# A change to a kernel

A Trainium2 kernel in raw Bass. Each change is traced through the code before it is run; then its result is given, and at the end why.

## The inputs

From the reference program:

~~~python
D_MODEL = 1024
BATCH = 1
SEQ = 256
DEPTH = 1
EPS = 1e-6
GDN_HEADS = 4
GDN_DK = 128
GDN_DV = 128
CONV_K = 4
CHUNK = 64
SWA_HEADS = 8
SWA_DH = 64
DILATED_BRANCHES = ((128, 1), (512, 4), (2048, 16))
SWA_BLOCK = 128
REL_BUCKETS = 32
REL_MAX_DIST = 2048
N_EXPERTS = 32
TOP_K = 4
D_FF = D_MODEL
SWIGLU_LIMIT = 7.0
SWIGLU_ALPHA = 1.702
MOE_BLOCK = 256
IN_WIDTHS = (GDN_HEADS * GDN_DK, GDN_HEADS * GDN_DK, GDN_HEADS * GDN_DV, GDN_HEADS * GDN_DV,
             GDN_HEADS, GDN_HEADS, SWA_HEADS * SWA_DH, SWA_HEADS * SWA_DH, SWA_HEADS * SWA_DH)
IN_DIM = sum(IN_WIDTHS)
CONV_DIM = 2 * GDN_HEADS * GDN_DK + GDN_HEADS * GDN_DV
MIX_WIDTH = GDN_HEADS * GDN_DV + SWA_HEADS * SWA_DH
kernel_name = 'hymba_gdn_dilated_swa_moe'
_drawn_inputs = setup_inputs
def setup_inputs(seed: int = 0) -> dict:
    key = jax.random.key(seed)
    ks = jax.random.split(key, 18)
    f32 = jnp.float32
    L = DEPTH
    nrm = jax.random.normal
    dt = jnp.exp(jax.random.uniform(ks[5], (L, GDN_HEADS), f32, math.log(1e-3), math.log(1e-1)))
    return {
        'x': nrm(ks[0], (BATCH, SEQ, D_MODEL), f32),
        'norm1_w': 1.0 + 0.05 * nrm(ks[1], (L, D_MODEL), f32),
        'w_in': nrm(ks[2], (L, D_MODEL, IN_DIM), f32) * D_MODEL ** -0.5,
        'conv_w': nrm(ks[3], (L, CONV_K, CONV_DIM), f32) * CONV_K ** -0.5,
        'a_log': jnp.log(jax.random.uniform(ks[4], (L, GDN_HEADS), f32, 1.0, 16.0)),
        'dt_bias': dt + jnp.log(-jnp.expm1(-dt)),
        'gdn_norm_w': 1.0 + 0.05 * nrm(ks[6], (L, GDN_DV), f32),
        'q_norm_w': 1.0 + 0.05 * nrm(ks[7], (L, SWA_DH), f32),
        'k_norm_w': 1.0 + 0.05 * nrm(ks[8], (L, SWA_DH), f32),
        'rel_bias': 0.5 * nrm(ks[9], (REL_BUCKETS, SWA_HEADS), f32),
        'w_out': nrm(ks[10], (L, MIX_WIDTH, D_MODEL), f32) * MIX_WIDTH ** -0.5,
        'norm2_w': 1.0 + 0.05 * nrm(ks[11], (L, D_MODEL), f32),
        'w_router': nrm(ks[12], (L, D_MODEL, N_EXPERTS), f32) * D_MODEL ** -0.5,
        'b_router': 0.01 * nrm(ks[13], (L, N_EXPERTS), f32),
        'w_gate_up': nrm(ks[14], (L, N_EXPERTS, D_MODEL, 2 * D_FF), f32) * D_MODEL ** -0.5,
        'b_gate_up': 0.01 * nrm(ks[15], (L, N_EXPERTS, 2 * D_FF), f32),
        'w_down': nrm(ks[16], (L, N_EXPERTS, D_FF, D_MODEL), f32) * D_FF ** -0.5,
        'b_down': 0.01 * nrm(ks[17], (L, N_EXPERTS, D_MODEL), f32),
    }
def setup_inputs(seed=0):
    import zlib
    import numpy as np
    out = dict(_drawn_inputs(seed))
    spreads = {}
    factors = {'k_norm_w': 4.171, 'b_gate_up': 8.0, 'b_down': 8.0}
    for name, (base, spread) in spreads.items():
        noise = np.random.default_rng([zlib.crc32(name.encode()), seed]).standard_normal(out[name].shape)
        drawn = base * np.exp(spread * noise) if base else spread * noise
        out[name] = __import__('jax').numpy.asarray(drawn.astype(out[name].dtype))
    for name, factor in factors.items():
        out[name] = (out[name] * factor).astype(out[name].dtype)
    return out
~~~

## The kernel

This version passes the check below. Parts that the changes do not touch are left out, as marked.

~~~python
import math
from contextlib import ExitStack
import concourse.bass as bass
import numpy as np
from concourse import mybir
ALU = mybir.AluOpType
ACT = mybir.ActivationFunctionType
AX_X = mybir.AxisListType.X
F32 = mybir.dt.float32
I32 = mybir.dt.int32
U32 = mybir.dt.uint32
P = 128
EPS = 1e-6
HG, DK = 4, 128
HS, DH = 8, 64
CONV_K = 4
BRANCHES = ((128, 1), (512, 4), (2048, 16))
REL_BUCKETS, REL_MAX_DIST = 32, 2048
N_EXP, TOP_K = 32, 4
LIMIT, ALPHA = 7.0, 1.702
FINE_BLOCKS = 10
LATE_BLOCKS, LAST_ORDER = 20, 24
END_PIECES = (0, 2, 4, 6, 7)
TABLE_BLOCK = 12
SLOTS = 64
MASKED = -1e30
FAR = 1e30
ABSENT = 1024.0
LOWEST = 3e38
# ... lines 30 to 42 left out
RING = [1, 0, *range(2, 12), "f0", "f1", "f2", "f3"]
LATE_UNITS = {12: 4, 13: 7, 14: 4}
def attention_order():
    text = ("z7 01 11 y8 02 z8 y9 12 z9 y10 13 03 14 z10 04 y11 05 n0 z11 06 f0 f1 15 f2 f3 y12 S0 z12 07 P0 S1 "
            "y13 z13 P1 08 T0 16 S2 09 O0 P2 17 T1 0A S3 O1 P3 0B y14 T2 0C 0M z14 1K s0 O2 S4 18 T3 P4 W0 O3 0N "
            "19 T4 0D 1A S5 O4 1B W1 P5 T5 X0 1C O5 1M X1 w0 1N W2 A0 H0 H1 1D R0 L0 W3 G0 M0 X2")
    names = {str(i): i for i in range(10)} | {"A": 10, "B": 11, "C": 12, "D": 13, "K": "K", "M": "M", "N": "N"}
    return [("gdn", int(w[0]), names[w[1]]) if w[0] in "01" else (w[0], int(w[1:]), None)
            for w in text.split()]
ORDER = attention_order()
PE_STAGES = {1, 2, 3, 4, 5, 6, 7, "K", 8, 9, 10, 11, 12, 13}
DVE_STAGES = PE_STAGES | {"M", "N"}
ACT_STAGES = {3, 4, 5, 7, 8, 9, "M", "N"}
# ... lines 56 to 59 left out
def stage_counts(stages):
    n, out = 0, {}
    for kind, t, s in ORDER:
        if kind == "gdn":
            n += s in stages
            out[t, s] = n
    return out
PE_DONE, DVE_DONE, ACT_DONE = (stage_counts(x) for x in (PE_STAGES, DVE_STAGES, ACT_STAGES))
GDN_SEQ = [(t, s) for kind, t, s in ORDER if kind == "gdn"]
def evacuated(user):
    return (RING + list(LATE_UNITS)).index(user) + 1
def z_bank(user):
    return LATE_UNITS[user] if user in LATE_UNITS else 5 + RING.index(user) % 3
class Tally:
    def __init__(self, eng, sem):
        self.eng, self.sem, self.n = eng, sem, 0
    def mark(self, ins):
        ins.then_inc(self.sem, 1)
        self.n += 1
    def step(self, ins):
        self.mark(ins)
        self.eng.wait_ge(self.sem, self.n)
def hybrid_layer(nc, x, norm1_w, w_in, conv_w, a_log, dt_bias, gdn_norm_w, q_norm_w, k_norm_w,
                 rel_bias, w_out, norm2_w, w_router, b_router, w_gate_up, b_gate_up, w_down,
                 b_down, dist_table, out):
    S, D = x.shape[1], x.shape[2]
    T = S // P
    KT = D // P
    C_GDN = 3 * HG * DK
    C_GATE, C_BA = C_GDN, C_GDN + HG * DK
    C_SWA = C_BA + 2 * HG
    MAXB = N_EXP + (S * TOP_K - N_EXP) // SLOTS + 1
    assert T == 2 and D == 1024 and w_in.shape[2] == C_SWA + 3 * HS * DH
    NB_MAX = MAXB - 1
    TW = S + P
    with ExitStack() as ctx:
        def sb(name, shape, dt=F32):
            return ctx.enter_context(nc.sbuf_tensor(name, shape, dt))
        def sem(name):
            return ctx.enter_context(nc.semaphore(name))
        SLOT = 2048
        ZPAD, ZSWA, MATS = 12 * (S + 4), 3 * T * 512, 6 * 512
        store = sb("store", [P, 4 * SLOT + ZPAD + ZSWA + MATS + 12 * SLOT])
        REST = 4 * SLOT + ZPAD + ZSWA + MATS
        END = REST + 8 * SLOT
        SIDE = END + 2 * SLOT
# ... lines 106 to 113 left out
        qkT = sb("qkT", [P, 2, HS // 2, S])
# ... lines 115 to 154 left out
        MAT = [dict(N=mats[:, 3 * t + 0], L=mats[:, 3 * t + 1], A=mats[:, 3 * t + 2],
                    D=zpm[:, 3 * t + 0], E=zpm[:, 3 * t + 1], F=zpm[:, 3 * t + 2],
                    G=a1m[:, 2 * t], H=a1m[:, 2 * t + 1], I=zswa[:, t], V=zswa[:, 2 + t])
# ... lines 158 to 164 left out
        pad, xgT, gt, up, sg, actT = (cv[:, m] for m in range(6))
# ... lines 166 to 171 left out
        SGT = qk[:, 1, 0:S]
        SEL = [qk[:, 1, S:S + P], rows_sel[:]]
        chosen = SEL
        oh_cur = qk[:, 1, S + T * SLOTS:S + T * SLOTS + SLOTS]
        SG = qk[:, 2, 0:T * 2 * SLOTS].rearrange("p (t s) -> p t s", t=T)
        RM = qk[:, 2, 256:256 + T * MAXB].rearrange("p (t b) -> p t b", t=T)
        GB = qk[:, 2, 256 + T * MAXB:256 + 2 * T * MAXB].rearrange("p (t b) -> p t b", t=T)
# ... lines 179 to 199 left out
        bank = [ctx.enter_context(nc.psum_tensor(f"bank{i}", [P, 512], F32)) for i in range(8)]
        swa_s = [bank[5], bank[6]]
        fd_dram = nc.dram_tensor("bias_by_distance", [HS, P, TW], F32, kind="Internal").ap()
# ... lines 203 to 225 left out
        l2_sq, l2_psum, l2_root, l2_done = sem("l2_sq"), sem("l2_psum"), sem("l2_root"), sem("l2_done")
        gdn_psum, gdn_dve, gdn_act = sem("gdn_psum"), sem("gdn_dve"), sem("gdn_act")
        s_psum, s_max, p_exp, p_ready, pt_psum, pt_ready, o_psum, o_ready = (
            sem(n) for n in ("s_psum", "s_max", "p_exp", "p_ready", "pt_psum", "pt_ready", "o_psum", "o_ready"))
        h_psum, h_ready, h_sq, h_rstd, hn_ready, hT_psum, hT_left, hT_right = (
            sem(n) for n in ("h_psum", "h_ready", "h_sq", "h_rstd", "hn_ready", "hT_psum", "hT_left", "hT_right"))
        lg_psum, lg_max, lg_exp, mask_ready, gates_ready, gT_psum, gT_ready = (
            sem(n) for n in ("lg_psum", "lg_max", "lg_exp", "mask_ready", "gates_ready", "gT_psum", "gT_ready"))
        cnt_psum, nb_ready, end_psum, rank_psum, rt_psum, rt_ready, tab_psum, tab_ready = (
            sem(n) for n in ("cnt_psum", "nb_ready", "end_psum", "rank_psum", "rt_psum", "rt_ready", "tab_psum",
                             "tab_ready"))
        w_used = sem("w_used")
        wgu_used, wdn_used = sem("wgu_used"), sem("wdn_used")
        g_min, sig_ready, act_ready, actT_psum, actT_ready = (
            sem(n) for n in ("g_min", "sig_ready", "act_ready", "actT_psum", "actT_ready"))
        nbl_psum, rmT_ready, gT_made = sem("nbl_psum"), sem("rmT_ready"), sem("gT_made")
        S_ready, SG_ready, oh_ready, SGT_psum, SGT_ready = (
            sem(n) for n in ("S_ready", "SG_ready", "oh_ready", "SGT_psum", "SGT_ready"))
        first_ready = sem("first_ready")
        xgT_psum, xgT_ready, y_ready, acc_done, out_ready = (
            sem(n) for n in ("xgT_psum", "xgT_ready", "y_ready", "acc_done", "out_ready"))
        counts_ready, off_psum, win_ready, pad_ready, chosen_ready, ch_psum, held, xs_ready = (
            sem(n) for n in ("counts_ready", "off_psum", "win_ready", "pad_ready", "chosen_ready", "ch_psum",
                             "held", "xs_ready"))
        up_step, out_left, out_right, st_right = (sem(n) for n in ("up_step", "out_left", "out_right", "st_right"))
        block = ctx.enter_context(nc.Block())
        win = w_in[0].rearrange("(k p) n -> p k n", p=P)
        PIECES = [512, 0, 1024, C_SWA, C_SWA + 512, C_SWA + 1024, C_GATE]
        CONV_AT = {1: 4, 2: 6, 3: 0, 4: 2, 5: 8, 6: 10}
        H_BANK, TURN_BANK, FIRST_BANK = [1, 0, 5, 6], [1, 0, 2, 3], [6, 2]
        L2_SQ = [sc[:, 0], sc[:, 1], a1m[:, 2], a1m[:, 3]]
        L2_BANK = [2, 3, 0, 1]
        def slot_at(slot, odd=0):
            if slot < 4:
                return slot * SLOT + odd * 4 * SLOT
            if slot < 8:
                return REST + (slot - 4) * SLOT + odd * 8 * SLOT
            return REST + (slot - 4) * SLOT
        def piece(j):
            at = slot_at(2 * (j % 4))
            return store[:, at:at + 2 * SLOT].rearrange("p (k n) -> p k n", n=512)
        def heads(ap, h=HG):
            return ap.rearrange("p (h n) -> p h n", h=h)
        def wide(cols, n):
            return cols.unsqueeze(2).to_broadcast([cols.shape[0], cols.shape[1], n])
        def each_head(mask):
            return mask.unsqueeze(1).to_broadcast([P, HG, P])
        def h_rows(t, k):
            return hn[:, t, k * P:(k + 1) * P]
        def expert_tile(e_ap, tile):
            if tile < 4:
                half, m = divmod(tile, 2)
                src = w_gate_up[0][e_ap, half * 4 * P:(half + 1) * 4 * P, :]
                return src.rearrange("a (p m i) n -> p m (a i n)", p=P, m=2)[:, m]
            half = tile - 4
            src = w_down[0][e_ap, half * 4 * P:(half + 1) * 4 * P, :]
            return src.rearrange("a (p c) n -> p (a c n)", p=P)
        def tile_dst(tile, odd=0):
            return store[:, bass.ds(slot_at(2 * tile, odd), 2 * SLOT)]
        def expert_half(e_ap, half):
            src = w_gate_up[0][e_ap, half * 4 * P:(half + 1) * 4 * P, :]
            return src.rearrange("a (p i) n -> p (a i n)", p=P)
        def half_dst(half, odd):
            return store[:, bass.ds(slot_at(4 * half, odd), 4 * SLOT)]
        side = tile_dst(3, 1)
        @block.sync
        def _(sp):
            sp.dma_start(hx[:, 0, :], x[0, 0:P, :]).then_inc(ld_x[0], 16)
            sp.dma_start(hx[:, 1, :], x[0, P:2 * P, :]).then_inc(ld_x[1], 16)
            c0 = PIECES[0]
            sp.dma_start(piece(0)[:, 0:4], win[:, 0:4, c0:c0 + 512]).then_inc(ld_first, 16)
            sp.dma_start(piece(0)[:, 4:], win[:, 4:, c0:c0 + 512]).then_inc(ld_win[0], 16)
            sp.dma_start(dtab, dist_table).then_inc(ld_rel, 16)
            sp.dma_start(cw_rows, conv_w[0].rearrange("i (c p) -> (i c) p", p=P)).then_inc(ld_rel, 16)
            for j, c0 in enumerate(PIECES):
                if j == 0:
                    continue
                if j >= 4:
                    sp.wait_ge(z_psum, 2 * (j - 4) + 3)
                sp.dma_start(piece(j), win[:, :, c0:c0 + 512]).then_inc(ld_win[j % 4], 16)
                if j == 3:
                    sp.wait_ge(dist_ready, 1)
# ... lines 308 to 331 left out
            for c in range(2):
                rows = slice(2 * N_EXP + N_EXP * c, 3 * N_EXP + N_EXP * c)
                sp.dma_start(bdn[rows, :], b_down[0][:, c * 512:(c + 1) * 512]).then_inc(ld_moe, 16)
            sp.wait_ge(pt_psum, 6)
            sp.wait_ge(gdn_dve, DVE_DONE[1, "N"])
# ... lines 337 to 344 left out
            def expert_of(b):
                return sp.value_load(nbl[0:1, bass.ds(b, 1)], min_val=0, max_val=N_EXP - 1)
            def load_down(m, e, off):
                for hf in range(2):
                    sp.wait_ge(wdn_used, 2 * m + (2 * off + hf - 1))
                    sp.dma_start(tile_dst(4 + hf), expert_tile(bass.ds(e, 1), 4 + hf)).then_inc(ld_tile[4 + hf], 16)
            def load_rows(m):
                for i in range(4):
                    sp.wait_ge(wgu_used, 4 * m + i - 3)
                    sp.wait_ge(ld_tile[i], 16 * m + 16)
                    sp.dma_start(tile_dst(i, (m + 1) % 2), expert_tile(slice(m + 1, m + 2), i)).then_inc(ld_tile[i], 16)
# ... lines 356 to 369 left out
            def load_block(m, e, e_next, down_at, whole, off=0, tiled=None):
                odd = sp.value_load(parity[0:1, bass.ds(m + (off + 1), 1)], min_val=0, max_val=1)
                for half in range(2):
# ... lines 373 to 380 left out
                    for i in (2 * half, 2 * half + 1):
                        sp.wait_ge(wgu_used, 4 * m + (4 * off + i - 3))
                        sp.wait_ge(ld_tile[i], 16 * tiled if tiled and i % 2 else 16 * m + (16 * off + 16))
                        sp.dma_start(tile_dst(i, odd), expert_tile(bass.ds(e_next, 1), i)).then_inc(ld_tile[i], 16)
                if down_at == 2:
                    load_down(m, e, off)
# ... lines 387 to 410 left out
            for i, f in enumerate(END_PIECES):
                half, last = f // 4, (END_PIECES + (KT,))[i + 1] - f
                c = slice(f % 4 * D, (f % 4 + last) * D)
                sp.dma_start(dst[half][:, c], src[half][:, c]).then_inc(ld_end[i], 16)
            for t in range(T):
                sp.wait_ge(out_left, t + 1)
# ... lines 417 to 468 left out
        def _(act):
# ... lines 470 to 492 left out
            for dst, src in small:
                act.dma_start(dst, src).then_inc(ld_small, 16)
            z = Tally(act, z_evac)
            def evac(u):
                act.wait_ge(z_psum, {1: 1, 0: 2}.get(u, u + 1))
                src = bank[z_bank(u)]
                if u == 0:
# ... lines 500 to 508 left out
            def flip(u):
                a, t = divmod(u, T)
                act.wait_ge(qkT_psum, u + 1)
                act.wait_ge(dec_dve, 2)
                z.mark(act.activation(qkT[:, a, :, t * P:(t + 1) * P],
                                      heads(bank[z_bank(f"f{u}")][:]), ACT.Copy,
                                      scale=col[:, 17 + a:18 + a]))
            si = Tally(act, silu_ready)
            def silu(u):
                act.wait_ge(conv_ready, u)
                v = conv[:, CONV_AT[u]:CONV_AT[u] + 2, :]
                si.mark(act.activation(v, v, ACT.Silu))
            l2q = Tally(act, l2_sq)
            def square(u):
                act.wait_ge(silu_ready, si.n)
                v = conv[:, CONV_AT[u]:CONV_AT[u] + 2, :].rearrange("p c s -> p (c s)")
                l2q.mark(act.activation(L2_SQ[u - 1], v, ACT.Square))
            da = Tally(act, dec_act)
            er = Tally(act, e_ready)
            def decays(t):
                act.wait_ge(gap_ready, 2 + t)
                er.mark(act.activation(MAT[t]["N"], MAT[t]["N"], ACT.Exp, scale=-1.0))
                er.mark(act.activation(MAT[t]["L"], MAT[t]["L"], ACT.Exp, scale=-1.0))
                er.mark(act.activation(MAT[t]["A"], MAT[t]["A"], ACT.Exp))
# ... lines 533 to 572 left out
            gs, hs, hl, hnr, le = (Tally(act, q) for q in (gsilu, h_sq, hT_left, hn_ready, lg_exp))
            def square_half(t, hf):
                act.wait_ge(h_ready, 2 * t + hf + 1)
                c = slice(hf * 512, (hf + 1) * 512)
                st.step(act.activation(hn[:, t, c], hx[:, t, c], ACT.Square,
                                       accum_out=nrm[:, 0, 2 * t + hf:2 * t + hf + 1]))
            def h_left(t):
                act.wait_ge(hT_psum, 2 * t + 1)
                if t:
                    act.wait_ge(lg_psum, t)
                hl.mark(act.copy(hnT[:, 0:4], heads(bank[TURN_BANK[2 * t]][:])))
            def h_sums(t):
                square_half(t, 0)
                st.step(act.activation(nrm[:, 0, 4 + t:5 + t], nrm[:, 0, 2 * t:2 * t + 1], ACT.Identity,
                                       bias=col[:, 0:1], scale=1.0 / D))
                h_left(t)
                square_half(t, 1)
                hs.mark(act.activation(nrm[:, 1, t:t + 1], nrm[:, 0, 2 * t + 1:2 * t + 2], ACT.Sqrt,
                                       bias=nrm[:, 0, 4 + t:5 + t], scale=1.0 / D))
            def h_normed(t):
                act.wait_ge(h_rstd, t + 1)
                hnr.mark(act.activation(hn[:, t, :].rearrange("q (h i p) -> q h i p", h=2, i=4),
                                        hx[:, t, :].rearrange("q (h p i) -> q h i p", h=2, i=4), ACT.Copy,
                                        scale=nrm[:, 1, 2 + t:3 + t]))
            def exps(t):
                act.wait_ge(lg_max, t + 1)
                le.mark(act.activation(ex[t], lg[t][:, 0:N_EXP], ACT.Exp, bias=nrm[:, 7, t:t + 1]))
            def fetch_table(func):
                st.step(act.activation(nrm[:, 0, 8:9], col[:, 2:3], func))
# ... lines 602 to 650 left out
            def gated(b):
                act.wait_ge(g_min, b + 1)
                act.activation(sg, gt, ACT.Sigmoid, scale=ALPHA).then_inc(sig_ready, 1)
            def evacuate(b):
                act.wait_ge(SGT_psum, b + 1)
                act.copy(SGT, bank[7][:, 0:S]).then_inc(SGT_ready, 1)
            def window(b):
                at8 = act.value_load(win_at[0:1, bass.ds(b, 1)], min_val=0, max_val=KT * S * TOP_K)
                act.wait_ge(wgu_used, 4 * b)
                act.copy(xgT.rearrange("p (i h s) -> p i h s", i=4, h=2),
                         flow[:, bass.ds(at8, KT * SLOTS)].rearrange("p (s h i) -> p i h s", h=2, i=4)
                         ).then_inc(xgT_ready, 1)
            def output(b, src, dst=yb):
                act.wait_ge(wdn_used, 2 * b + 2)
                act.copy(dst, src[:]).then_inc(y_ready, 1)
            def expert_block(b):
                gated(b)
                evacuate(b)
                window(b + 1)
                output(b, bank[7])
# ... lines 671 to 703 left out
            gated(two_less + 1)
            act.wait_ge(SGT_psum, two_less + 2)
            act.copy(SGT_last, bank[6][:, 0:S]).then_inc(SGT_ready, 1)
            output(two_less, bank[7])
# ... lines 708 to 714 left out
        def _(dve):
# ... lines 716 to 719 left out
            def rstd_diag(t):
                dve.wait_ge(x_sq, t + 1)
                st.step(dve.reciprocal(nrm[:, 1, 2 + t:3 + t], nrm[:, 1, t:t + 1]))
                dg.mark(dve.tensor_scalar(diag[t], ident[:], nrm[:, 1, 2 + t:3 + t], None, ALU.mult))
            xt = Tally(dve, xnT_ready)
            def turned_x(i):
                t, q = divmod(i, 2)
                dve.wait_ge(xT_psum, i + 1)
                xt.mark(dve.tensor_tensor(xnT[:, 4 * q:4 * q + 4, t * P:(t + 1) * P], heads(bank[i][:]),
                                          wide(w12[:, 4 * q:4 * q + 4], P), ALU.mult))
# ... lines 730 to 815 left out
            def h_add(t):
                for hf in range(2):
                    dve.wait_ge(h_psum, 2 * t + hf + 1)
                    v = hx[:, t, hf * 512:(hf + 1) * 512]
                    hr.mark(dve.tensor_tensor(v, bank[H_BANK[2 * t + hf]][:], v, ALU.add))
            def h_right(t):
                dve.wait_ge(hT_psum, 2 * t + 2)
                hrt.mark(dve.tensor_copy(hnT[:, 4:8], heads(bank[TURN_BANK[2 * t + 1]][:])))
# ... lines 824 to 836 left out
            def place(t):
                dve.wait_ge(rank_psum, t + 1)
                st.step(dve.scalar_tensor_tensor(out=rm[t], in0=bank[7][:, 32 * t:32 * t + N_EXP], scalar=ABSENT,
                                                 in1=gone[t], op0=ALU.add, op1=ALU.add))
                sr.mark(dve.tensor_tensor(SEL[t].rearrange("p (b s) -> p b s", b=2),
                                          iota_p[:, 0:SLOTS].unsqueeze(1).to_broadcast([P, 2, SLOTS]),
                                          wide(rm[t][:, 0:2], SLOTS), ALU.is_equal))
            def shares(t):
                dve.wait_ge(lg_exp, t + 1)
                st.step(dve.tensor_tensor(share[t], ex[t], mask[t], ALU.mult))
                st.step(dve.reduce_sum(nrm[:, 7, 2 + t:3 + t], share[t], AX_X))
                st.step(dve.reciprocal(nrm[:, 7, 4 + t:5 + t], nrm[:, 7, 2 + t:3 + t]))
                st.step(dve.tensor_scalar(gates[t], share[t], nrm[:, 7, 4 + t:5 + t], None, ALU.mult))
            n_exp = 0
            for kind, a, s in ORDER:
# ... lines 852 to 888 left out
                if kind == "gdn":
                    t, m = a, MAT[a]
                    X, Y, Z = bank[2 * t], bank[2 * t + 1], bank[4]
# ... lines 892 to 915 left out
                        st.step(dve.tensor_tensor(heads(m["I"]), heads(Y[:]), wide(gd[:, 10, t], P), ALU.mult))
# ... lines 917 to 924 left out
                            st.mark(dve.tensor_tensor(heads(m["I"]), heads(Y[:]), wide(gd[:, 8, t], P), ALU.mult))
# ... lines 926 to 982 left out
            st.step(dve.reduce_sum(oh4[:, 0:N_EXP], ident[:].rearrange("p (c f) -> p f c", c=4), AX_X))
            dve.tensor_copy(oh_cur, oh4[:, 0:1].to_broadcast([P, SLOTS])).then_inc(oh_ready, 1)
            st.mark(dve.memset(minus_one, -1.0))
            h_add(1)
# ... lines 987 to 990 left out
            def turned_rows(b, half):
                dve.wait_ge(xgT_psum, half + 1)
                fr[half].mark(dve.tensor_tensor((xgT_second if b else xgT).rearrange("p (i h s) -> p i h s", i=4, h=2)[:, :, half],
                                                heads(bank[FIRST_BANK[half]][:])[:, :, SLOTS * b:SLOTS * (b + 1)],
                                                wide(w2p[:, 4 * half:4 * half + 4], SLOTS), ALU.mult))
# ... lines 996 to 999 left out
            def counts():
                for half in range(2):
                    turned_rows(1, half)
                dve.wait_ge(cnt_psum, 1)
                st.step(dve.tensor_copy(cnt, bank[3][0:N_EXP, 0:1]))
                st.step(dve.tensor_scalar(within, ones[0:N_EXP, :], cnt, float(SLOTS), ALU.mult, ALU.min))
                Tally(dve, counts_ready).mark(dve.scalar_tensor_tensor(out=beyond, in0=ones[0:N_EXP, :], scalar=cnt,
                                                                       in1=within, op0=ALU.mult, op1=ALU.subtract))
            def both(f):
                st.mark(f(0))
                st.step(f(1))
# ... lines 1011 to 1024 left out
            cr = Tally(dve, chosen_ready)
            def choose(chunk):
                if chunk:
                    st.step(dve.tensor_scalar(pos4, pos4, -float(P), None, ALU.add))
                both(lambda t: dve.tensor_scalar(chosen[t], iota_p[:], pos4[:, 4 * t:4 * t + 1], None, ALU.is_equal))
                for k in range(1, TOP_K):
                    for t in range(T):
                        ins = dve.scalar_tensor_tensor(out=chosen[t], in0=iota_p[:],
                                                       scalar=pos4[:, 4 * t + k:4 * t + k + 1], in1=chosen[t],
                                                       op0=ALU.is_equal, op1=ALU.add)
                        if k == TOP_K - 1:
                            cr.mark(ins)
                        elif t:
                            st.step(ins)
                        else:
                            st.mark(ins)
            def first_chunk():
                counts()
                positions()
                choose(0)
            xs = Tally(dve, xs_ready)
            hold, hd = (up, sg), Tally(dve, held)
            def sorted_half(chunk, half):
                at = KT * P * chunk
                return flow[:, at:at + KT * P].rearrange("p (s k) -> p k s", k=KT)[:, 4 * half:4 * half + 4]
            def sorted_rows(chunk):
                for half in range(2):
                    dve.wait_ge(ch_psum, 16 if chunk == 7 else 2 * chunk + half + 1)
                    src, w2 = heads(bank[6 - half][:]), wide(w2p[:, 4 * half:4 * half + 4], P)
                    if chunk == 6:
                        hd.mark(dve.tensor_tensor(heads(hold[half]), src, w2, ALU.mult))
                    else:
                        xs.mark(dve.tensor_tensor(sorted_half(chunk, half), src, w2, ALU.mult))
            def expert_block(b, last=False, chunk=None, beside=None, turned=bank[4]):
                if chunk is not None:
                    choose(chunk)
                for t in range(T):
                    ins = dve.tensor_scalar(SG[:, t, :].rearrange("p (a s) -> p a s", a=2),
                                            iota_p[:, 0:SLOTS].unsqueeze(1).to_broadcast([P, 2, SLOTS]),
                                            RM[:, t, bass.ds(b, 1)], GB[:, t, bass.ds(b, 1)],
                                            ALU.is_equal, ALU.mult)
                ins.then_inc(SG_ready, 1)
                if beside is not None:
                    beside()
                dve.wait_ge(wgu_used, 4 * b + 4)
                dve.tensor_scalar(gt, bank[4][:], LIMIT, None, ALU.min).then_inc(g_min, 1)
                dve.tensor_scalar(up, bank[5][:], LIMIT, -LIMIT, ALU.min, ALU.max).then_inc(up_step, 1)
                dve.wait_ge(up_step, 2 * b + 1)
                dve.wait_ge(g_min, b + 1)
                dve.scalar_tensor_tensor(out=up, in0=up, scalar=1.0, in1=gt, op0=ALU.add,
                                         op1=ALU.mult).then_inc(up_step, 1)
                if not last:
                    dve.tensor_copy(oh_cur, oh4[:, bass.ds(b + 1, 1)].to_broadcast([P, SLOTS])
                                    ).then_inc(oh_ready, 1)
                dve.wait_ge(up_step, 2 * b + 2)
                dve.wait_ge(sig_ready, b + 1)
                dve.tensor_tensor(gt.rearrange("q (c r) -> q r c", c=4), up.rearrange("q (r c) -> q r c", c=4),
                                  sg.rearrange("q (r c) -> q r c", c=4), ALU.mult).then_inc(act_ready, 1)
                dve.wait_ge(actT_psum, b + 1)
                dve.tensor_copy(actT_last if last else actT, turned[:]).then_inc(actT_ready, 1)
                if chunk is not None:
                    sorted_rows(chunk)
            expert_block(0, beside=first_chunk)
            sorted_rows(0)
            for b in range(1, FINE_BLOCKS):
                expert_block(b, chunk={1: 1, 3: 2, 5: 3, 7: 4, 8: 5, 9: 6}.get(b))
            choose(7)
            sorted_rows(7)
            dve.wait_ge(held, 2)
            for half in range(2):
                xs.mark(dve.tensor_copy(sorted_half(6, half), heads(hold[half])))
            dve.wait_ge(xs_ready, 16)
            with dve.Fori(FINE_BLOCKS, TABLE_BLOCK) as b:
                expert_block(b)
            g4 = Tally(dve, gates_ready)
            for t in range(T):
                g4.mark(dve.tensor_copy(gates4[t].rearrange("p (c e) -> p c e", c=4),
                                        gates[t].unsqueeze(1).to_broadcast([P, 4, N_EXP])))
            nb = Tally(dve, nb_ready)
            st.step(dve.tensor_scalar(more, cnt, float(SLOTS), None, ALU.is_gt))
            for j in range(2, S // SLOTS):
                ins = dve.scalar_tensor_tensor(out=more, in0=cnt, scalar=float(j * SLOTS), in1=more,
                                               op0=ALU.is_gt, op1=ALU.add)
                (st.step if j < S // SLOTS - 1 else nb.mark)(ins)
            def later_tables():
                dve.wait_ge(end_psum, 1)
                tr = Tally(dve, tab_ready)
                st.mark(dve.tensor_scalar(extra_at, bank[6][0:N_EXP, 443:444], -float(SLOTS), None, ALU.add))
                st.step(dve.tensor_scalar(col[0:N_EXP, 25:27], bank[6][0:N_EXP, 440:442], float(N_EXP), None, ALU.add))
                st.step(dve.tensor_scalar(oh, iota_b[:], beg, None, ALU.is_ge))
                st.step(dve.scalar_tensor_tensor(out=oh, in0=iota_b[:], scalar=end, in1=oh, op0=ALU.is_lt,
                                                 op1=ALU.mult))
                st.step(dve.tensor_scalar(since, iota_b[:], beg, 1.0, ALU.subtract, ALU.add))
                tr.mark(dve.tensor_scalar(nbl[0:1, MAXB:MAXB + 1], bank[6][0:1, 442:443], float(N_EXP), None, ALU.add))
                rt = Tally(dve, rt_ready)
# ... lines 1120 to 1147 left out
        def _(pe):
# ... lines 1149 to 1165 left out
            def ring_bank(user):
                i = RING.index(user)
                if i >= 3:
                    pe.wait_ge(z_evac, i - 2)
                return bank[z_bank(user)]
            def take_shared(step):
                for users, first in ((BANK4, None), (BANK7, ("z", "f2", None))):
                    if step not in users:
                        continue
                    i = users.index(step)
                    kind, a, s = (users[i - 1] if i else first) or ("", 0, None)
                    if kind == "z":
                        pe.wait_ge(z_evac, evacuated(a))
                    elif kind == "gdn":
                        pe.wait_ge(gdn_dve, DVE_DONE[a, s])
                    elif kind:
                        pe.wait_ge(pt_ready if kind == "T" else o_ready, a + 1)
# ... lines 1183 to 1243 left out
            def l2_sum(u):
                if u >= 2:
                    pe.wait_ge(gap_ready, u)
                pe.wait_ge(l2_sq, u + 1)
                l2.mark(mm(bank[L2_BANK[u]][:], ones[:], L2_SQ[u], start=True, stop=True))
# ... lines 1249 to 1263 left out
            def project(i, ks):
                t, hf = divmod(i, 2)
                for k in ks:
                    lhsT = mix_gdn[:, k] if k < HG else mix_swa[:, k - HG]
                    last = mm(bank[H_BANK[i]][:], lhsT[:, t * P:(t + 1) * P],
                              wout[:, k, hf * 512:(hf + 1) * 512], start=k == HG, stop=k == HG - 1)
                return last
            def add_residual(t, hf):
                mm(bank[2 * t + hf][:], ident[:], hx[:, t, 512 * hf:512 * (hf + 1)], start=True, stop=False,
                   skip_group_check=True)
            def add_mixture(t):
                pe.wait_ge(gT_ready, t + 1)
                for hf in range(2):
                    rows = slice(2 * N_EXP + N_EXP * hf, 3 * N_EXP + N_EXP * hf)
                    mm(bank[2 * t + hf][:], gT[t][rows, :], bdn[rows, :], start=False, stop=False,
                       skip_group_check=True)
            ht, lp, rk = (Tally(pe, q) for q in (hT_psum, lg_psum, rank_psum))
            def turn(i):
                t, q = divmod(i, 2)
                pe.wait_ge(h_ready, i + 1)
                for k in range(4):
                    c = (4 * q + k) * P
                    ins = tp(bank[TURN_BANK[i]][:, k * P:(k + 1) * P], hx[:, t, c:c + P], ident[:])
                ht.mark(ins)
            def logits(t, half):
                if half == 0:
                    pe.wait_ge(wr_ready, 1)
                    if t:
                        pe.wait_ge(S_ready, t)
                pe.wait_ge(hT_right if half else hT_left, t + 1)
                for k in range(4 * half, 4 * half + 4):
                    ins = mm(bank[4][:, 32 * t:32 * t + N_EXP], hnT[:, k], wr[:, k, :],
                             start=k == 0, stop=k == KT - 1)
                if half:
                    lp.mark(ins)
            def ranks(t):
                pe.wait_ge(mask_ready, t + 1)
                ins = mm(bank[7][:, 32 * t:32 * t + N_EXP], ustr[:], mask[t], start=t == 0, stop=True,
                         skip_group_check=True)
                if t == 0:
                    ins = mm(bank[7][:, 32:64], ones[:], mask[0], start=False, stop=False, skip_group_check=True)
                rk.mark(ins)
            def gather(t, ks=range(KT)):
                for k in ks:
                    c = (k % 4) * P
                    ins = mm(bank[FIRST_BANK[k // 4]][:, c:c + P], h_rows(t, k), SEL[t],
                             start=t == 0 and k % 4 == 0, stop=t == T - 1, skip_group_check=True)
                return ins
            for kind, a, s in ORDER:
# ... lines 1313 to 1360 left out
                if kind == "gdn":
                    t, m = a, MAT[a]
                    X, Y, Z = bank[2 * t], bank[2 * t + 1], bank[4]
# ... lines 1364 to 1371 left out
                    take_shared((kind, t, s))
                    def product(dst, lhsT, rhs, start=True, stop=True):
                        for h in range(HG):
                            c = slice(h * P, (h + 1) * P)
                            last = mm(dst[:, c], lhsT(h) if callable(lhsT) else lhsT[:, c],
                                      rhs(h) if callable(rhs) else rhs[:, c], start=start, stop=stop)
                        return last
                    def flip(dst, src):
                        for h in range(HG):
                            c = slice(h * P, (h + 1) * P)
                            last = tp(dst[:, c], src(h) if callable(src) else src[:, c], ident[:])
                        return last
# ... lines 1384 to 1487 left out
            def offsets():
                before = ustr[0:N_EXP, 0:N_EXP]
                pe.wait_ge(first_ready, 2)
                pe.wait_ge(xgT_ready, 2)
                pe.wait_ge(counts_ready, 1)
                mm(bank[6][:, 96:96 + 2 * N_EXP], within, ustr[0:N_EXP, 0:2 * N_EXP], start=True, stop=False,
                   skip_group_check=True)
                Tally(pe, off_psum).mark(mm(bank[6][:, 128:128 + N_EXP], beyond, before, start=False, stop=True,
                                            skip_group_check=True))
            def chunk_half(c, half):
                if half == 0:
                    pe.wait_ge(chosen_ready, T * c + T)
                if isinstance(c, int) and c == 7:
                    pe.wait_ge(held, half + 1)
                elif not isinstance(c, int) or c:
                    pe.wait_ge(xs_ready, 2 * c + (half - 1))
                for i in range(4):
                    for t in range(T):
                        ins = mm(bank[6 - half][:, i * P:(i + 1) * P], h_rows(t, 4 * half + i), chosen[t],
                                 start=t == 0, stop=t == T - 1)
                ins.then_inc(ch_psum, 1)
            def combine(final=False, ts=range(T)):
                turned, y = (SGT_last, yb_last) if final else (SGT, yb)
                for t in ts:
                    for hf in range(2):
                        last = mm(bank[2 * t + hf][:], turned[SLOTS * hf:SLOTS * (hf + 1), t * P:(t + 1) * P],
                                  y[SLOTS * hf:SLOTS * (hf + 1), :], start=False, stop=False,
                                  skip_group_check=True)
                        if final:
                            last.then_inc(acc_done, 1)
            def turn_tables():
                pe.wait_ge(gates_ready, T)
                for t in range(T):
                    ins = tp(bank[6][:, t * P:(t + 1) * P], gates4[t], ident[:])
                Tally(pe, gT_psum).mark(ins)
                for t in range(T):
                    ins = tp(bank[6][0:N_EXP, S + t * P:S + (t + 1) * P], rm[t], ident[:])
                Tally(pe, rt_psum).mark(ins)
            def later_blocks():
                pe.wait_ge(nb_ready, 1)
                pe.wait_ge(gT_ready, T)
                pe.wait_ge(rmT_ready, 1)
                mm(bank[6][0:N_EXP, 440:441], ucum[0:N_EXP, 0:N_EXP], more, start=True, stop=True)
                mm(bank[6][0:N_EXP, 441:442], ustr[0:N_EXP, 0:N_EXP], more, start=True, stop=True)
                mm(bank[6][0:N_EXP, 443:444], ustr[0:N_EXP, 0:N_EXP], beyond[:, 0:1], start=True, stop=False)
                mm(bank[6][0:N_EXP, 443:444], ones[0:N_EXP, 0:N_EXP], within[:, 0:1], start=False, stop=True)
                Tally(pe, end_psum).mark(mm(bank[6][0:1, 442:443], ones[0:N_EXP, 0:1], more, start=True, stop=True))
            def block_rows():
                pe.wait_ge(rt_ready, 1)
                pe.wait_ge(tab_ready, 5)
                mm(bank[6][0:1, 320:320 + MAXB], col[0:N_EXP, 8:9], oh, start=True, stop=True)
                mm(bank[6][0:1, 384:384 + MAXB], extra_at, oh, start=True, stop=False)
                Tally(pe, nbl_psum).mark(mm(bank[6][0:1, 384:384 + MAXB], minus_one, ohr, start=False, stop=True))
            def block_tables():
                pe.wait_ge(tab_ready, 7)
                for t in range(T):
                    c = slice(t * MAXB, (t + 1) * MAXB)
                    mm(bank[6][:, c], rmT[:, t], oh, start=True, stop=False)
                    mm(bank[6][:, c], ones[0:N_EXP, :], ohr, start=False, stop=True)
                    mm(bank[6][:, 128 + t * MAXB:128 + (t + 1) * MAXB], gT[t][0:N_EXP, :], oh,
                       start=True, stop=True)
                ins = mm(bank[6][:, 256:256 + MAXB], rep4[:], oh, start=True, stop=True)
                Tally(pe, tab_psum).mark(ins)
            def gate_up(b, odd, whole=False, tiled=None, beside={}):
                early = isinstance(b, int) and b < 2
                rows = xgT_second if early and b else xgT
                if early and not b:
                    pe.wait_ge(ld_moe, 16 * 6)
                pe.wait_ge(oh_ready, b + 1)
                order = [(bank[4], 0, 0), (bank[4], 1, 512), (bank[5], 0, 1024), (bank[5], 1, 1536)]
                for c, (dst, hf, c0) in enumerate(order):
                    mm(dst[SLOTS * hf:SLOTS * (hf + 1), :], oh_cur[N_EXP * c:N_EXP * (c + 1), :],
                       bgu[N_EXP * c:N_EXP * (c + 1), :], start=True, stop=False)
                for k in range(KT):
                    if k % 4 == 0:
                        pe.wait_ge(ld_tile[k // 2], 16 * (b + 1))
                    elif k % 4 == 2 and not whole:
                        pe.wait_ge(ld_tile[k // 2], 16 * tiled if tiled else 16 * (b + 1))
                    if k == 6 and isinstance(b, int) and b == 1:
                        pe.wait_ge(ld_side, 16)
                    if early and k == 0:
                        pe.wait_ge(first_ready, b + 1)
                    elif k == (4 if early else 0):
                        pe.wait_ge(xgT_ready, b + 1)
                    c = (k % 4) * P + (k // 4) * SLOTS
                    for dst, hf, c0 in order:
                        ins = mm(dst[SLOTS * hf:SLOTS * (hf + 1), :], rows[:, c:c + SLOTS],
                                 store[:, slot_at(k, odd) + c0:slot_at(k, odd) + c0 + 512], start=False, stop=k == KT - 1)
                    if k % 2:
                        ins.then_inc(wgu_used, 1)
                    if k in beside:
                        beside[k]()
            def turn_gates(b, dst=bank[7]):
                pe.wait_ge(SG_ready, b + 1)
                for t in range(T):
                    ins = tp(dst[:, t * P:(t + 1) * P], SG[:, t, :], ident[:])
                ins.then_inc(SGT_psum, 1)
            def turn_act(b, dst=bank[4]):
                pe.wait_ge(act_ready, b + 1)
                for c in range(4):
                    ins = tp(dst[:, c * P:(c + 1) * P], gt[:, c * P:(c + 1) * P], ident[:])
                ins.then_inc(actT_psum, 1)
            def turns(b, chunk=None):
                turn_gates(b)
                if chunk is not None:
                    chunk_half(chunk, 0)
                turn_act(b)
                if chunk is not None:
                    chunk_half(chunk, 1)
                pe.wait_ge(actT_ready, b + 1)
                pe.wait_ge(SGT_ready, b + 1)
            def down(b, half, last_at=None):
                last = last_at is not None
                dst, turned = (bank[5], actT_last) if last else (bank[7], actT)
                at = last_at if last else slot_at(8)
                early = isinstance(b, int) and b < 2
                apart = isinstance(b, int) and (b, half) in ((1, 0), (2, 1))
                if apart:
                    pe.wait_ge(ld_extra, 16 * (b + 1))
                elif not last:
                    pe.wait_ge(ld_tile[4 + half], 16 * (b + 1) if early else 16 * b)
                for f in range(4 * half, 4 * half + 4):
                    if last and f in END_PIECES:
                        pe.wait_ge(ld_end[END_PIECES.index(f)], 16)
                    w = store[:, at + f * D:at + (f + 1) * D]
                    if apart:
                        w = extra[:, (f - 4 * half) * D:(f - 4 * half + 1) * D]
                    c = (f % 4) * P + (f // 4) * SLOTS
                    for hf in range(2):
                        ins = mm(dst[SLOTS * hf:SLOTS * (hf + 1), :], turned[:, c:c + SLOTS],
                                 w[:, hf * 512:(hf + 1) * 512], start=f == 0, stop=f == KT - 1)
                ins.then_inc(wdn_used, 1)
            def rest(b, chunk=None):
                turns(b, chunk)
                down(b, 0)
                if isinstance(chunk, int) and chunk == 6:
                    chunk = 7
                    chunk_half(chunk, 0)
                    chunk_half(chunk, 1)
                down(b, 1)
                if chunk is not None:
                    pe.wait_ge(xs_ready, 14 if isinstance(chunk, int) and chunk == 7 else 2 * chunk + 2)
            def expert_block(b, odd, chunk=None):
                gate_up(b, odd)
                pe.wait_ge(y_ready, b)
                combine()
                rest(b, chunk)
            def later_block(b, odd, tiled=None):
                gate_up(b, odd, whole=tiled is None, tiled=tiled)
                pe.wait_ge(y_ready, b)
                combine()
                rest(b)
            def table_block(b, odd):
                turn_tables()
                gate_up(b, odd, whole=True, beside={1: later_blocks, 3: block_rows, 5: block_tables})
                pe.wait_ge(y_ready, b)
                combine()
                for t in range(T):
                    add_mixture(t)
                rest(b)
            def last_two(b, odd):
                gate_up(b, odd, tiled=FINE_BLOCKS + 2)
                pe.wait_ge(y_ready, b)
                combine()
                turn_gates(b)
                turn_act(b, bank[6])
                gate_up(b + 1, 1 - odd, tiled=FINE_BLOCKS + 3)
                pe.wait_ge(actT_ready, b + 1)
                pe.wait_ge(SGT_ready, b + 1)
                down(b, 0)
                turn_gates(b + 1, bank[6])
                turn_act(b + 1)
                down(b, 1)
                pe.wait_ge(actT_ready, b + 2)
                down(b + 1, 0, last_at=slot_at(0, odd))
                down(b + 1, 1, last_at=slot_at(0, odd))
                pe.wait_ge(y_ready, b + 1)
                combine(ts=(0,))
                pe.wait_ge(SGT_ready, b + 2)
                pe.wait_ge(y_ready, b + 2)
                combine(final=True, ts=(0,))
                combine(ts=(1,))
                combine(final=True, ts=(1,))
            gate_up(0, 0, beside={3: offsets})
            for hf in range(2):
                add_residual(1, hf)
            rest(0, 0)
            expert_block(1, 1, 1)
# ... lines 1676 to 1701 left out
_INS = ["x", "norm1_w", "w_in", "conv_w", "a_log", "dt_bias", "gdn_norm_w", "q_norm_w", "k_norm_w", "rel_bias",
        "w_out", "norm2_w", "w_router", "b_router", "w_gate_up", "b_gate_up", "w_down", "b_down"]
def kernel(**inputs):
# ... lines 1705 to 1710 left out
    for name in _INS + ["dist_table"]:
# ... lines 1712 to 1714 left out
        args.append(nc.dram_tensor(f"in_{name}_dram", a.shape, _mybir.dt.from_np(a.dtype), kind="ExternalInput").ap())
    shape = inputs["x"].shape
    args.append(nc.dram_tensor("out_dram", shape, _mybir.dt.float32, kind="ExternalOutput").ap())
# ... lines 1718 to 1721 left out
~~~

## The check

Each version is built for the chip and then run in the instruction-level simulator with its race detector on. The run must end, and the outputs must be finite and agree with the reference within bounds. A version can fail by a data race, a semaphore race, a deadlock, NaN or inf, wrong values, a read of memory that it has not written, or a refusal by the build. The simulator fills memory that was never written with NaN and refuses most reads of bytes that still belong to an earlier tile. The race detector takes semaphore waits and drains, with what follows from them, as order. Queue order serves between TensorE's matmuls and transposes, except in the row-tile case below; on another engine it does not order a compute instruction's write after an earlier compute instruction's read, whatever the distance. It also counts as data races, when nothing orders them, two engines on one PSUM bank and 32-partition quadrant, reads included; two matmuls from different row tiles of one tiling mode into one bank and quadrant; and two Pool instructions in which different Q7 cores both read or both write the same 16 partitions, the cores being counted from each operand's start partition. A wait on an engine's compute instruction covers its earlier compute instructions. Most reads of SBUF or PSUM bytes last written under another tensor's name are refused, padding included.

## Change 1, to the kernel above

~~~diff
--- before.py
+++ after.py
@@ -241,7 +241,7 @@
         nbl_psum, rmT_ready, gT_made = sem("nbl_psum"), sem("rmT_ready"), sem("gT_made")
         S_ready, SG_ready, oh_ready, SGT_psum, SGT_ready = (
             sem(n) for n in ("S_ready", "SG_ready", "oh_ready", "SGT_psum", "SGT_ready"))
-        first_ready = sem("first_ready")
+        first_ready, gate_psum = sem("first_ready"), sem("gate_psum")
         xgT_psum, xgT_ready, y_ready, acc_done, out_ready = (
             sem(n) for n in ("xgT_psum", "xgT_ready", "y_ready", "acc_done", "out_ready"))
         counts_ready, off_psum, win_ready, pad_ready, chosen_ready, ch_psum, held, xs_ready = (
@@ -1066,20 +1066,21 @@
                 ins.then_inc(SG_ready, 1)
                 if beside is not None:
                     beside()
+                dve.wait_ge(gate_psum, b + 1)
+                dve.tensor_scalar(gt, bank[4][:], LIMIT, None, ALU.min).then_inc(g_min, 1)
+                dve.wait_ge(g_min, b + 1)
+                dve.wait_ge(sig_ready, b + 1)
+                dve.tensor_tensor(sg, gt, sg, ALU.mult).then_inc(up_step, 1)
                 dve.wait_ge(wgu_used, 4 * b + 4)
-                dve.tensor_scalar(gt, bank[4][:], LIMIT, None, ALU.min).then_inc(g_min, 1)
                 dve.tensor_scalar(up, bank[5][:], LIMIT, -LIMIT, ALU.min, ALU.max).then_inc(up_step, 1)
-                dve.wait_ge(up_step, 2 * b + 1)
-                dve.wait_ge(g_min, b + 1)
-                dve.scalar_tensor_tensor(out=up, in0=up, scalar=1.0, in1=gt, op0=ALU.add,
-                                         op1=ALU.mult).then_inc(up_step, 1)
+                dve.wait_ge(up_step, 2 * b + 2)
+                dve.scalar_tensor_tensor(out=gt.rearrange("q (c r) -> q r c", c=4),
+                                         in0=up.rearrange("q (r c) -> q r c", c=4), scalar=1.0,
+                                         in1=sg.rearrange("q (r c) -> q r c", c=4), op0=ALU.add,
+                                         op1=ALU.mult).then_inc(act_ready, 1)
                 if not last:
                     dve.tensor_copy(oh_cur, oh4[:, bass.ds(b + 1, 1)].to_broadcast([P, SLOTS])
                                     ).then_inc(oh_ready, 1)
-                dve.wait_ge(up_step, 2 * b + 2)
-                dve.wait_ge(sig_ready, b + 1)
-                dve.tensor_tensor(gt.rearrange("q (c r) -> q r c", c=4), up.rearrange("q (r c) -> q r c", c=4),
-                                  sg.rearrange("q (r c) -> q r c", c=4), ALU.mult).then_inc(act_ready, 1)
                 dve.wait_ge(actT_psum, b + 1)
                 dve.tensor_copy(actT_last if last else actT, turned[:]).then_inc(actT_ready, 1)
                 if chunk is not None:
@@ -1569,10 +1570,15 @@
                         pe.wait_ge(first_ready, b + 1)
                     elif k == (4 if early else 0):
                         pe.wait_ge(xgT_ready, b + 1)
-                    c = (k % 4) * P + (k // 4) * SLOTS
-                    for dst, hf, c0 in order:
-                        ins = mm(dst[SLOTS * hf:SLOTS * (hf + 1), :], rows[:, c:c + SLOTS],
-                                 store[:, slot_at(k, odd) + c0:slot_at(k, odd) + c0 + 512], start=False, stop=k == KT - 1)
+                    parts = {KT - 2: (), KT - 1: [(j, q) for q in (order[:2], order[2:]) for j in (k - 1, k)]}
+                    for j, quarters in parts.get(k, [(k, order)]):
+                        c = (j % 4) * P + (j // 4) * SLOTS
+                        for dst, hf, c0 in quarters:
+                            ins = mm(dst[SLOTS * hf:SLOTS * (hf + 1), :], rows[:, c:c + SLOTS],
+                                     store[:, slot_at(j, odd) + c0:slot_at(j, odd) + c0 + 512], start=False,
+                                     stop=j == KT - 1)
+                        if j == KT - 1 and quarters[0][0] is bank[4]:
+                            ins.then_inc(gate_psum, 1)
                     if k % 2:
                         ins.then_inc(wgu_used, 1)
                     if k in beside:
@@ -1588,12 +1594,11 @@
                     ins = tp(dst[:, c * P:(c + 1) * P], gt[:, c * P:(c + 1) * P], ident[:])
                 ins.then_inc(actT_psum, 1)
             def turns(b, chunk=None):
-                turn_gates(b)
+                turn_act(b)
                 if chunk is not None:
                     chunk_half(chunk, 0)
-                turn_act(b)
-                if chunk is not None:
                     chunk_half(chunk, 1)
+                turn_gates(b)
                 pe.wait_ge(actT_ready, b + 1)
                 pe.wait_ge(SGT_ready, b + 1)
             def down(b, half, last_at=None):
@@ -1649,8 +1654,8 @@
                 gate_up(b, odd, tiled=FINE_BLOCKS + 2)
                 pe.wait_ge(y_ready, b)
                 combine()
+                turn_act(b, bank[6])
                 turn_gates(b)
-                turn_act(b, bank[6])
                 gate_up(b + 1, 1 - odd, tiled=FINE_BLOCKS + 3)
                 pe.wait_ge(actT_ready, b + 1)
                 pe.wait_ge(SGT_ready, b + 1)
~~~

### Trace

1. Hunks in order.
 - Semaphores: `gate_psum` is added beside `first_ready`.
 - Vector `expert_block`: `gt` is taken from bank 4 on `gate_psum`, `sg` is multiplied by `gt` in place, `up` is read from bank 5 on `wgu_used`, and a single fused op writes the rearranged `gt`. `up_step`, `act_ready` and `oh_cur` are reordered.
 - `gate_up`: the matmuls of k=6 move to k=7. Both bank 4 quarters run first with the `gate_psum` increment, then the bank 5 quarters.
 - `turns`: `turn_act` goes first, then the chunk halves, then `turn_gates` (banks 4, 6, 5, 7; `SG`, `gt`).
 - `last_two`: `turn_act(b, bank[6])` now precedes `turn_gates(b)`.

2. `gate_up` at the end of its loop.
 - At k=6, `parts` gives `()`, so no matmul is issued, and 6 % 2 = 0 means the stale `ins` is not incremented.
 - At k=7 the pairs are (6, bank 4), (7, bank 4), (6, bank 5), (7, bank 5). The second fires `gate_psum` on its last matmul; the fourth's last matmul carries `wgu_used`. These are different instructions.
 - For j=6, c = 2*128+64 = 320; for j=7, c = 448, as before. `stop` falls on j=7.
 - The waits on `ld_tile[3]` and `ld_side` stand at k=6, ahead of these reads. The third `wgu_used` (k=5) still covers tile 2 only, and the fourth covers tile 3.
 - The `beside` keys 1, 3 and 5 precede the change. Accumulation and tile release are unharmed.

3. Counts for block 0 on the vector queue.
 - `gate_psum` reaches 1 once per `gate_up`, so `b + 1` is right for b=0, for b=1 (2), and inside the runtime loops.
 - `up_step` gets one increment from the `sg` product and one from `up`. The wait of 2b+2 covers both, and all increments come from one queue.
 - Does bank 4 meet an engine conflict? While the vector engine reads bank 4, the tensor engine writes only bank 5. Bank 4 is next written by `turn_act` after `act_ready`, or in `last_two` by `gate_up(b + 1)`, which is queued after the `act_ready` wait in `turn_act(b, bank[6])`. Both follow that read.

4. Can the new early waits close a cycle?
 - The vector engine waits on `sig_ready`. The scalar engine's `gated(b)` needs only `g_min`, which is incremented just before.
 - Scalar `evacuate(b)` then waits for `SGT_psum`, now behind `turn_act` and the chunk halves. `turn_act` needs `act_ready`, which depends on the already issued sigmoid. `chunk_half(c, 0)` needs `chosen_ready`, raised before the `gt` read.
 - In block 0, `first_chunk` runs before the `gate_psum` wait, and `offsets` at k=3 does not depend on it. No cycle appears on these lines.

5. Reuse of `gt`, `sg`, `up`.
 - The final op overwrites `gt`. Its readers were the sigmoid (covered by `sig_ready`) and the `sg` product (covered by `up_step`).
 - The product over `sg` in place follows the sigmoid's write by `sig_ready`.
 - In block b+1, `up` is overwritten after the final op of block b read it. The vector engine has meanwhile waited on `actT_psum`, which follows `act_ready`, so that is closed.
 - The sigmoid of b+1 writes `sg` after `g_min` b+2, raised later still. The held rows of chunk 6 in `up` and `sg` are written after `actT_psum`, and copied out before `dve.wait_ge(xs_ready, 16)`.
 - Operands are SBUF tiles or one PSUM source with fp32 output, legal for this engine.

6. `oh_cur` is rewritten after `dve.wait_ge(wgu_used, 4 * b + 4)`, so the bias matmuls that read it are done. `chunk_half(c, 1)` writes bank 5 after `turn_act`'s `act_ready`, so the vector read of bank 5 is past.

7. `SG` after the reordered `turns`. Who stops block b+1 from overwriting `SG` while `turn_gates(b)` reads it?
 - Reader: `tp(dst[:, t * P:(t + 1) * P], SG[:, t, :], ident[:])`, ending in `SGT_psum`.
 - Writer: `dve.tensor_scalar(SG[:, t, :]...` at the top of the next vector `expert_block`.
 - `SGT_psum` is waited on by the scalar engine; the printed vector block has no such wait. In the old order `turn_gates(b)` preceded `turn_act(b)`, so `dve.wait_ge(actT_psum, b + 1)` covered the transposes. Now `actT_psum` fires before `turn_gates`.

8. Trip by hand, b=0 to b=1.
 - Tensor queue: `turn_act(0)` raises `actT_psum` to 1, the chunk halves raise `ch_psum` to 1 and 2, then `turn_gates(0)` reads `SG`.
 - Vector queue: it waits `actT_psum` 1, copies `actT`, then `sorted_rows(0)` waits `ch_psum` 1 and 2. Block 1 runs `choose(1)`, whose steps wait only on the engine's own semaphore, and then writes `SG` with b=1.
 - `ch_psum` 2 is incremented by the last matmul before `turn_gates(0)`, so it does not cover the transposes. Nothing orders the read of `SG` and the write.
 - The Trainium skill's architecture page says the engines are independent and that unsynchronised access to the same memory is a hazard; a head start for the transposes is not an order.

9. Other trips. From b=1 to b=2 there is no `choose`, and the last vector wait is again `ch_psum` (4), before `turn_gates(1)`; the gap is open too. Block 2 carries no chunk, so only `actT_psum` stands before block 3's `choose(2)` and `SG` write. From b=9 to b=10, `sorted_rows(7)` waits `ch_psum` 16, raised after `turn_gates(9)`, so that one boundary is ordered. Within the runtime loop each trip is open again.

10. `last_two` has the same shape: `turn_act(b, bank[6])` raises `actT_psum` before `turn_gates(b)` reads `SG`, while the next vector block rewrites `SG` after that count. Bank 6's reuse by `turn_gates(b + 1, bank[6])` is closed by `pe.wait_ge(actT_ready, b + 1)`.

11. Weighing. The split accumulation, the counts and the activation buffers hold. The missing order between `turn_gates(0)` reading `SG` and block 1 writing it exists on every schedule, and the race detector goes by waits, not timing. Nothing traced earlier stops the run. The forecast is a data race on `SG`, first at the boundary of blocks 0 and 1; wrong combine weights would be only a possible consequence.

Verdict before the run: it fails with a data race (chance of passing: 4 in 100).

### Result

The version failed with a data race.

~~~text
RaceCondition: Single-core race (core 0)
WRITE(qkT) without proper synchronization with prior op READ(qkT) which is PE instruction #636, but this WRITE is only synchronized with PE instructions through #635.
Prior Instruction I-3544 :  PE Matmult wait:S[SG_ready]>=1 out=[dt.float32@bank7_set:[[512, 128], [1, 128]]] in=[dt.float32@ident_set:[[128, 128], [1, 128]], dt.float32@qkT_set+1024:[[2048, 128], [1, 128]]] start_tensor_calc=True stop_tensor_calc=True is_transpose=True tile_size=(128, 128) tile_position=(0, 0) 
Current Instruction I-2194 : DVE TensorScalarPtr out=[dt.float32@qkT_set+1024:[[2048, 128], [1, 128]]] in=[dt.float32@iota_p_set:[[128, 128], [0, 2], [1, 64]], dt.float32@qkT_set+1281:[[2048, 128], [1, 1]], dt.float32@qkT_set+1377:[[2048, 128], [1, 1]]] op0=AluOpType.is_equal reverse0=False op1=AluOpType.mult reverse1=False apply_transpose=False is_tensor_scalar_addr=False is_scalar_tensor_tensor=False is_tensor_tensor_scan=False negate_second_output=False 
~~~

## Trying a fix

Steps 7 and 8 found this. PE #636, waiting for `SG_ready` 1, is the first transpose of `turn_gates(0)`; DVE I-2194 rewrites `SG` at `qkT_set+1024`, covered only through #635. One `SGT_psum` wait per vector block also closes the boundaries of steps 9 and 10.

~~~diff
--- before.py
+++ after.py
@@ -1084,4 +1084,5 @@
                 dve.wait_ge(actT_psum, b + 1)
                 dve.tensor_copy(actT_last if last else actT, turned[:]).then_inc(actT_ready, 1)
+                dve.wait_ge(SGT_psum, b + 1)
                 if chunk is not None:
                     sorted_rows(chunk)
~~~

`SGT_psum` rises once per block on the last transpose, so count `b + 1` orders both reads of `SG` before the next write. No cycle is visible: `turn_gates` needs `SG_ready`, already raised, and the chunk halves before it need only the previous chunk's `xs_ready` or `held`. In `last_two` the awaited transposes precede anything needing the next vector block. A second fault in left-out lines is the remaining risk. Chance of passing: 88 in 100.

The patched version passed the check.

The run confirms, in the simulator and not on a chip, that the patched version passes. The wait on `SGT_psum` cures the fault and leaves the split accumulation whole. Placed ahead of `sorted_rows(chunk)` and the next `choose`, it gives up their overlap with `turn_gates`. The forecast's "need only" is false: `pe.wait_ge(chosen_ready, T * c + T)` counts too, though `choose` raises it earlier.

## Why change 1 failed

The deciding rule is the check's: a wait on an engine's compute instruction covers its earlier compute instructions, and so not later ones. In the passing kernel `turn_gates(b)` came before `turn_act(b)`, so `dve.wait_ge(actT_psum, b + 1)` covered the reads of `SG`.

On a chip the hazard is real: the Trainium skill's architecture page calls unsynchronised concurrent access to one memory a hazard between independent engines. How often it would corrupt `SG` there is not run.

The trace in hindsight. The decision fell in steps 7 and 8. One clause of step 3 is false: after the bank 5 matmuls the tensor engine may go on to `add_residual` or `combine()`, which write banks 0 to 3, while the vector engine still reads bank 4. Bank 4 itself stays free of conflict, so that step's conclusion stands. Step 2 gives the `ld_tile[3]` wait without its condition `not whole`; whole blocks rest on `load_block`, partly left out. Step 10 rests on vector calls that are left out; the wait inside `expert_block` covers them too if they go through that function, as its parameters `last` and `turned` suggest. The failing run settles the boundary of blocks 0 and 1. The pass of the patched version, which adds only this wait, settles the split accumulation and the buffers of steps 2 to 6 for the simulator only; the other open boundaries were not reported separately.

To carry over. When a change reorders two instruction groups on one engine, list every buffer the moved group reads or writes, and check whether another engine's later conflicting access to it was ordered only by the semaphore of the group that used to follow.
